# A change to a kernel

A Trainium2 kernel in raw Bass. Each change is traced through the code before it is run; then its result is given, and at the end why.

## The inputs

From the reference program:

~~~python
D_MODEL = 2048
BATCH = 1
SEQ = 256
DEPTH = 1
CTX_LEN = 256
GRID_W = 64
HEAD_DIM = 128
ATT_W = (3 * D_MODEL) // 4
N_Q_HEADS = ATT_W // HEAD_DIM
N_KV_HEADS = 4
Q_PER_KV = N_Q_HEADS // N_KV_HEADS
KV_W = N_KV_HEADS * HEAD_DIM
FNET_W = D_MODEL // 4
N_FNET_GROUPS = 4
FNET_GROUP = FNET_W // N_FNET_GROUPS
ROPE_THETA = 10000.0
ROPE_AXIS_DIM = HEAD_DIM // 2
ROPE_NFREQ = ROPE_AXIS_DIM // 2
Q_BLOCK = 128
EPS = 1e-6
OFF_Q = 0
OFF_K = OFF_Q + ATT_W
OFF_V = OFF_K + KV_W
OFF_ZA = OFF_V + KV_W
OFF_UB = OFF_ZA + ATT_W
OFF_ZB = OFF_UB + FNET_W
OFF_GA = OFF_ZB + FNET_W
OFF_GB = OFF_GA + D_MODEL
IN_W = OFF_GB + D_MODEL
R_ZA = 0
R_UB = OFF_UB - OFF_ZA
R_ZB = OFF_ZB - OFF_ZA
R_GA = OFF_GA - OFF_ZA
R_GB = OFF_GB - OFF_ZA
SB_HEADS = 16
SB_HEAD_DIM = 128
SB_BLOCK = 128
GDN_HEADS = 16
GDN_K_DIM = 128
GDN_V_DIM = 128
GDN_CONV = 4
GDN_CHUNK = 64
D_FF = -(-8 * D_MODEL // (3 * 256)) * 256
D_SB = SB_HEADS * SB_HEAD_DIM
D_GDN_K = GDN_HEADS * GDN_K_DIM
def setup_inputs(seed=0):
    out = dict(first_inputs(seed))
    for name, value in second_inputs(seed + 1).items():
        if name != "x":
            out[name + "_2"] = value
    return out
def setup_inputs(seed=0):
    import zlib
    import numpy as np
    out = dict(_drawn_inputs(seed))
    spreads = {}
    factors = {'ctx': 3.473,
     'b_ada': 8.0,
     'norm_g': 8.0,
     'q_norm_g': 8.0,
     'k_norm_g': 8.0,
     'final_g': 5.395,
     'b_mod_2': 2.756,
     'norm1_w_2': 8.0,
     'q_norm_w_2': 26.307,
     'k_norm_w_2': 28.749,
     'o_norm_w_2': 8.0,
     'norm2_w_2': 8.0}
    for name, (base, spread) in spreads.items():
        noise = np.random.default_rng([zlib.crc32(name.encode()), seed]).standard_normal(out[name].shape)
        drawn = base * np.exp(spread * noise) if base else spread * noise
        out[name] = __import__('jax').numpy.asarray(drawn.astype(out[name].dtype))
    for name, factor in factors.items():
        out[name] = (out[name] * factor).astype(out[name].dtype)
    return out
~~~

## The kernel

This version passes the check below. Parts that the changes do not touch are left out, as marked.

~~~python
from contextlib import ExitStack
import numpy as np
import concourse.bass as bass
from concourse import mybir
F32 = mybir.dt.float32
F32R = mybir.dt.float32r
ALU = mybir.AluOpType
ACT = mybir.ActivationFunctionType
AX = mybir.AxisListType
P = 128
D = 2048
T = 256
M = T // P
KT = D // P
W = 512
G4 = W // P
CK = 2
EPS = 1e-6
HD = 128
ATT = 1536
NKV = 4
# ... lines 22 to 31 left out
RAW = 6
HL = 3
# ... lines 34 to 37 left out
SBH = 2
ADA_TE = 8
# ... lines 40 to 43 left out
class Stripe:
    def __init__(self, phase, o, chunks, src, buf, k0, kind, dst=None):
        self.phase, self.o, self.chunks, self.src, self.buf, self.k0 = phase, o, chunks, src, buf, k0
        self.kind, self.dst = kind, dst
class Track:
    def __init__(self, eng, items):
        self.eng, self.items, self.steps, self.due = eng, list(items), None, None
    def run(self, beat):
        while True:
            if self.steps is None:
                if not self.items or self.items[0][0] > beat:
                    return
                self.base, steps, arg = self.items.pop(0)
                self.steps = steps(self.eng, arg)
                self.due = next(self.steps, None)
            if self.due is None:
                self.steps = None
                continue
            if self.base + self.due > beat:
                return
            self.due = next(self.steps, None)
class Chain:
    def __init__(self, eng, sem):
        self.eng, self.sem, self.n = eng, sem, 0
    def __call__(self, ins):
        self.n += 1
# ... lines 70 to 81 stand in the diff
            st.prev = evs[st.ev - 2] if st.ev >= 2 else None
            evs.append(st)
            if st.kind == "store":
                stores[st.slot] += 1
                st.sto = stores[st.slot]
                st.sn = sum(stores)
            else:
                res += 1
# ... lines 90 to 96 stand in the diff
        def sb(name, shape, dt=F32):
            return ctx.enter_context(nc.sbuf_tensor(name, shape, dt))
        sems = {}
        class Sems:
            def __getitem__(self, name):
                if name not in sems:
                    sems[name] = ctx.enter_context(nc.semaphore(name))
                return sems[name]
# ... lines 105 to 111 stand in the diff
        c.ident, c.upper, c.strict, c.levels = (consts[k] for k in ("ident", "upper", "strict", "levels"))
        c.mask, c.dft_d, c.dft_n, c.rope = (consts[k] for k in ("mask", "dft_d", "dft_n", "rope"))
        c.c_cols, c.b_ada, c.b_vec = (consts[k] for k in ("c_cols", "b_ada", "b_vec"))
        c.g1, c.g2, c.g3, c.q_g, c.k_g = (consts[k] for k in ("g1", "g2", "g3", "q_g", "k_g"))
        c.q2_g, c.k2_g, c.o_g, c.a_log, c.dt_bias = (consts[k] for k in ("q2_g", "k2_g", "o_g", "a_log", "dt_bias"))
        ones = sb("ones", [P, P])
        silu_c = sb("silu_c", [P, 3, KT])
        sc_tmp = sb("sc_tmp", [P, 3, KT])
        mod1 = sb("mod1", [P, 4 * ADA_TE, 2])
        modv = sb("modv", [P, 4 * (ADA_VE + 24)])
        A = sb("A", [P, 4, KT])
        stat = sb("stat", [P, 8])
        neghalf = sb("neghalf", [P, 32])
        qgs = sb("qgs", [P, HD])
        gd = sb("gd", [P, 8, M * NH2])
        b_hi = sb("b_hi", [P, KT, 2 * NH2], F32R)
        b_lo = sb("b_lo", [P, KT, 2 * NH2], F32R)
# ... lines 129 to 135 stand in the diff
        hT = [sb("hT_hi", [P, KT, T], F32R), sb("hT_lo", [P, KT, T], F32R)]
        ost = sb("ost", [P, 2, M, W])
        mraw = sb("mraw", [P, 2, CK, W])
        macc = sb("macc", [P, W])
        aff = sb("aff", [P, 2, W])
        norm_d = aff[:].rearrange("p k n -> p (k n)").rearrange("p (j t) -> p j t", t=T)
        sq_junk = aff[:, 1]
        with ExitStack() as one:
            fT = [one.enter_context(nc.sbuf_tensor("fT_hi", [P, 24, T], F32R)),
                  one.enter_context(nc.sbuf_tensor("fT_lo", [P, 24, T], F32R))]
            E = one.enter_context(nc.sbuf_tensor("E", [P, 4, D], F32))
        ff_sig, ff_row, mg_tmp = E[:, 0, 0:M * W], E[:, 1, 0:M * W], E[:, 1, M * W:]
        mg_gate = [E[:, 2 + h].rearrange("p (k m n) -> p k m n", k=2, m=M) for h in range(2)]
        ARENA = 48 * 256 + 4 * D
        arena = sb("arena", [P, ARENA])
        ba_rows = arena[0:2 * NH2, KT * T:KT * T + T]
        braw = arena[:, KT * T:KT * T + KT * 2 * NH2].rearrange("p (t n) -> p t n", t=KT)
        def carver(at=0):
# ... lines 154 to 164 left out
            return take
        def bank(b, n=512):
# ... lines 167 to 173 stand in the diff
        def cols_of(t, col):
# ... lines 175 to 186 stand in the diff
            stripe("in1", SC, tile_of(w_in, k * W), hT, 0, "store", cols_of(dram.p1, k * W))
        for k in range(4):
# ... lines 189 to 210 left out
        for k in range(4):
            st = stripe("dna", 2 * FA, tile_of(a["w_down_2"], k * W), fT, 0, "store", cols_of(dram.ya, k * W))
# ... lines 213 to 223 stand in the diff
        def wait(eng, sem, value):
            if value > 0:
                eng.wait_ge(sem, value)
        def landed(eng, st):
            eng.wait_ge(s[f"stored{st.slot}"], 16 * st.sto)
        def freed(eng, st):
# ... lines 230 to 232 left out
            elif st.kind == "rows":
                eng.wait_ge(s["res_mul"], st.res)
            elif st.kind == "mb":
                eng.wait_ge(s["mg_tmp"], st.mg + 1)
            else:
# ... lines 238 to 245 stand in the diff
        for j, (base, step) in enumerate(mod_from):
            base = max(base, max(sum_at, default=-1) + 1)
            for k in range(MC):
# ... lines 249 to 262 stand in the diff
            sp.dma_start(raw[:, slot], st.src(kc)).then_inc(s[f"raw{slot}"], 16)
        def load_mod(sp, beat):
            if beat in mod_at:
                j, mk = mod_at[beat]
                wait(sp, s["mod_ve"], j * KT + (mk - 1) * CK)
                sp.dma_start(mraw[:, mk % 2], MODS[j][0](mk)).then_inc(s[f"mraw{mk % 2}"], 16)
        def store(sp, st):
            if st.kind == "store":
                sp.wait_ge(s["ev_act"], st.sn)
                sp.wait_ge(s["ev_dve"], st.sn)
                sp.dma_start(st.dst, ost[:, st.slot]).then_inc(s[f"stored{st.slot}"], 16)
            elif st.phase == "dnb":
                sp.wait_ge(s["res"], st.res)
                sp.dma_start(mp(y_out[0])[:, :, st.o * W:(st.o + 1) * W], E[:, 0:2, st.o * W:(st.o + 1) * W]).then_inc(
                    s["out_st"], 16)
        def stream_sp(sp, items):
# ... lines 279 to 286 stand in the diff
                load_mod(sp, beat + 2)
                if beat - HL in ends:
                    store(sp, ends[beat - HL])
# ... lines 290 to 301 stand in the diff
                                    ALU.subtract).then_inc(s["lo"], 1)
        def staging(eng, st):
# ... lines 304 to 332 left out
                nc.vector.tensor_tensor(E[:, 0:2, cols], o, bm(E[:, 2, cols], M), ALU.mult).then_inc(s["res"], 1)
            else:
                nc.vector.tensor_tensor(E[:, 0:2, cols], E[:, 0:2, cols], o, ALU.add).then_inc(s["res"], 1)
# ... lines 336 to 387 left out
        def norm_hi_act(act, u, q):
            a_col, b_col = a_cols(2 + u)
# ... lines 390 to 400 left out
        def norm_lo_dve(dve, u, q):
            a_col, _ = a_cols(2 + u)
            for j in range(G4):
                kt = q * G4 + j
# ... lines 405 to 407 left out
        def stream_act(act, items, hooks):
            sides = [Track(act, l) for l in items]
            for n in range(HL):
                split_hi(act, n)
            for beat in range(CHUNKS):
                if beat + HL < CHUNKS:
                    split_hi(act, beat + HL)
                st = ends.get(beat)
                if st is not None:
                    if st.kind == "store":
                        evac(act, st, 0, lambda dst, src: nc.scalar.copy(dst, src), "ev_act")
                    elif st.kind == "rows":
# ... lines 420 to 425 stand in the diff
                    hooks[beat + 1](act)
        def stream_dve(dve, items, hooks):
            sides = [Track(dve, l) for l in items]
            for n in range(HL):
                split_lo(dve, n)
            for beat in range(CHUNKS):
                if beat in mod_at:
                    mod_dve(dve, *mod_at[beat])
                if beat + HL < CHUNKS:
                    split_lo(dve, beat + HL)
                st = ends.get(beat)
                if st is not None:
                    if st.kind == "store":
                        evac(dve, st, 1, lambda dst, src: nc.vector.tensor_copy(dst, src), "ev_dve")
                    elif st.kind == "rows":
# ... lines 441 to 447 stand in the diff
                if beat in sum_at:
                    j = sum_at[beat]
                    dve.wait_ge(s["mod_sum"], j + 1)
                    col = modv[:, j * G4:(j + 1) * G4]
                    nc.vector.tensor_reduce(col, bank(S[of_chunk[beat][0].idx - 1].bank).rearrange("p (j k) -> p j k", j=G4),
                                            AX.X, ALU.add).then_inc(s["mod_ev"], 1)
                    dve.wait_ge(s["mod_ev"], j + 1)
                    nc.vector.tensor_tensor(col, col, c.b_vec[:, j * G4:(j + 1) * G4], ALU.add).then_inc(s["mod_b"], 1)
# ... lines 456 to 461 stand in the diff
                pe.wait_ge(s["gT_lo"], (2 * kc + 1) // QPK + 1)
            if st.kind == "mb" and kc == 0:
                pe.wait_ge(s["fn_lo"], M)
            if st.phase == "out1":
                pe.wait_ge(s["ff_lo"], M * (kc // 2 + 1))
# ... lines 467 to 474 left out
            if st.phase == "dnb":
                pe.wait_ge(s["ff_lo"], M * (8 + FA + kc // 2 + 1))
        def stream_pe(pe, items, hooks):
            sides = [Track(pe, l) for l in items]
            summed = 0
            for n, (st, kc) in enumerate(of_chunk):
# ... lines 481 to 491 stand in the diff
                            x = st.buf[xp][:, st.k0 + kc * CK + t, m * P:(m + 1) * P]
                            pe.matmul(bank(st.bank + m), x, w_hi[:, n % HL, t],
                                      start=(kc == 0 and t == 0 and xp == 0), stop=False)
                pe.wait_ge(s["lo"], n + 1)
                for t in range(CK):
                    for m in range(M):
                        x = st.buf[0][:, st.k0 + kc * CK + t, m * P:(m + 1) * P]
                        mm = pe.matmul(bank(st.bank + m), x, w_lo[:, n % HL, t], start=False,
                                       stop=(kc == st.chunks - 1 and t == CK - 1))
                mm.then_inc(s["pe"], 1)
                if n in sum_at:
                    pe.wait_ge(s["mod_ve"], (sum_at[n] + 1) * KT)
                    last = S[st.idx - 1]
                    freed(pe, last)
                    for j in range(G4):
                        mm = pe.transpose(bank(last.bank)[:, j * P:(j + 1) * P], macc[:, j * P:(j + 1) * P], c.ident[:])
                    mm.then_inc(s["mod_sum"], 1)
                    summed = sum_at[n] + 1
                for side in sides:
                    side.run(n)
        def mod_dve(dve, j, mk):
            done = j * KT
            dve.wait_ge(s[f"mraw{mk % 2}"], 16 * (j * (MC // 2) + mk // 2 + 1))
            for t in range(CK):
                kt = mk * CK + t
                col = silu_c[:, MODS[j][1], kt:kt + 1]
                wait(dve, s["mod_ve"], done + kt)
                if kt == 0:
                    wait(dve, s["mod_sum"], j)
                    ins = nc.vector.tensor_scalar(macc[:], mraw[:, mk % 2, t], col, None, ALU.mult)
                else:
                    ins = nc.vector.scalar_tensor_tensor(macc[:], mraw[:, mk % 2, t], col, macc[:], ALU.mult,
# ... lines 524 to 598 left out
        def ep_dve(dve, st):
            f = st.f
            yield 0
            for m in range(M):
                dve.wait_ge(s["ff_hi"], 2 * f + m + 1)
                nc.vector.tensor_tensor(ep_to(st, 1, m), bank(4 + m).rearrange("p (j t) -> p j t", j=G4),
                                        ep_to(st, 0, m).bitcast(F32), ALU.subtract).then_inc(s["ff_lo"], 1)
        for phase in ("ab1", "ab2", "ffa", "ffb"):
# ... lines 607 to 688 stand in the diff
        fg = a["final_g"].rearrange("(o d) -> o d", o=1).to_broadcast([P, D])
# ... lines 690 to 703 left out
        def load_rows(sp, name, m):
            for nm, mm, slot, src in LOADS:
                if (nm, mm) == (name, m):
                    sp.dma_start(row_at(slot), src(m)).then_inc(s[f"row{slot}"], 16)
        def loaded(eng, name, m, slot):
            n = next(k for k, (nm, mm, sl, _) in enumerate(LOADS) if (nm, mm, sl) == (name, m, slot))
            eng.wait_ge(s[f"row{slot}"], 16 * sum(l[2] == slot for l in LOADS[:n + 1]))
        R_AT = {("x", 0): 0, ("x", 1): 1, ("ctx", 0): 2, ("ctx", 1): 3, ("r1a", 0): 4, ("r1a", 1): 5, ("r1b", 0): 6,
                ("r1b", 1): 7, ("r2", 0): 8, ("r2", 1): 9}
        def square_act(act, key, src, junk):
            r = R_AT[key]
            wait(act, s["rms_ss"], r)
            nc.scalar.activation(junk, src, ACT.Square, accum_out=stat[:, r % 2:r % 2 + 1]).then_inc(s["rms_ss"], 1)
        def mean_dve(dve, key):
            r = R_AT[key]
            dve.wait_ge(s["rms_ss"], r + 1)
            nc.vector.tensor_scalar(stat[:, 2 + r % 2:3 + r % 2], stat[:, r % 2:r % 2 + 1], 1.0 / D, EPS, ALU.mult,
                                    ALU.add).then_inc(s["rms_ms"], 1)
            dve.wait_ge(s["rms_rs"], r + 1)
            return stat[:, 4 + r % 2:5 + r % 2]
# ... lines 724 to 728 left out
        def gate_row_dve(no, col, base=False):
            def steps(dve, i):
                dve.wait_ge(s["mod_b"], col // 4 + 4)
                for g in range(4):
# ... lines 733 to 735 left out
                    for j in range(G4):
                        ins = nc.vector.tensor_scalar(aff[:, g % 2, j * P:(j + 1) * P], c.ident[:],
# ... lines 738 to 786 left out
        at = Bag()
        at.e1, at.p, at.pT, at.o = take(6 * HD), take(2, 512), take(2, 512), take(M, QPK, HD)
        at.qT, at.kT, at.v, at.z = take(QPK * T), take(2 * T), take(4, HD), take(M, QPK, HD)
        at.ss, at.ms, at.rs, at.mx, at.sm, at.rr = take(16), take(16), take(16), take(8), take(8), take(8)
# ... lines 791 to 797 stand in the diff
            landed(sp, S[2 + 2 * i])
            landed(sp, S[3 + 2 * i])
            wait(sp, s["at_q"], 2 * i)
            sp.dma_start(at.qk[:, 0:6].rearrange("p (m n) d -> p m (n d)", m=M),
                         mp(dram.p1)[:, :, 2 * W * i:2 * W * i + QPK * HD]).then_inc(s["at_ld"], 16)
# ... lines 803 to 811 left out
        def bc(v, n):
            return v.unsqueeze(2).to_broadcast([P, v.shape[1], n])
        def bm(v, n):
            return v.unsqueeze(1).to_broadcast([P, n, v.shape[1]])
# ... lines 816 to 956 left out
        fn.u = at.qk.rearrange("p r d -> p (r d)")[:, 0:M * W].rearrange("p (m n) -> p m n", m=M)
# ... lines 958 to 964 stand in the diff
            landed(sp, S[11])
            sp.wait_ge(s["at_q"], 2 * NKV)
            sp.dma_start(fn.u, mp(dram.p1)[:, :, OFF_UB:OFF_UB + W]).then_inc(s["fn_ld"], 16)
            sp.dma_start(fn.z.rearrange("p (m n) -> p m n", m=M), mp(dram.p1)[:, :, OFF_ZB:OFF_ZB + W]).then_inc(
# ... lines 969 to 1033 left out
        BETA, LOGG, GC, GE, EGC, KDEC, BEG, GTMP = range(8)
# ... lines 1035 to 1448 left out
                GQ.done(q.tensor_tensor(grs, gms, neghalf[:, 0:16], ALU.pow), "rs")
# ... lines 1450 to 1516 left out
        def ob_pe(pe, k):
            yield 0
            m, q = divmod(k, G4)
            loaded(pe, "ob", m, 4 + m)
# ... lines 1521 to 1530 stand in the diff
            for m in range(M):
                tr_pe(pe, T_AT["oa"] + M * q + m, row_at(4 + m)[:, q * W:(q + 1) * W])
# ... lines 1533 to 1543 stand in the diff
            SA.after(dve, i, "sq")
            SV.done(vec.tensor_scalar(bms, bss, 1.0 / HD, EPS, ALU.mult, ALU.add), "ms")
# ... lines 1546 to 1558 left out
            SV.done(vec.scalar_tensor_tensor(bs, bz, 0.0, bl, ALU.max, ALU.add), "sp")
            SV.after(dve, i, "sp")
            for h in range(SBH):
                for lo, hi in ((0, P), (P, ZW)):
                    rev = slice(hi - 1, lo - 1 if lo else None, -1)
                    ins = vec.tensor_tensor_scan(bw[:, h, rev], bs[:, h, rev], zero[:, 0:hi - lo], 0.0, ALU.add,
# ... lines 1565 to 1577 left out
        def sb_act(act, i):
            A_ = nc.scalar
# ... lines 1580 to 1602 left out
        def sb_pe(pe, i):
            row = lambda k, m, h: (k * M + m) * SBH + h
# ... lines 1605 to 1632 left out
                                       stop=(n == m))
# ... lines 1634 to 1642 stand in the diff
        def gates_sp(sp, t):
# ... lines 1644 to 1648 left out
                sp.wait_ge(s["sb_st"], 16 * SB_TURNS)
# ... lines 1650 to 1661 stand in the diff
            for st in turns_of("ab1"):
                items.append((st.n0 - 3 if st.turn < 2 else st.n0 - 2,
# ... lines 1664 to 1680 left out
        def _(pool):
# ... lines 1682 to 1698 left out
            for m in range(M):
                pool.dma_start(rows(dram.h2, m), E[:, m]).then_inc(s["r_st"], 16)
        @block.scalar
        def _(act):
            chain = Chain(act, s["act_chain"])
# ... lines 1704 to 1724 stand in the diff
            def norm_h2(act):
# ... lines 1726 to 1744 left out
            sbs = [(SB_AT[j], sb_act, j) for j in range(SB_TURNS)] + [(OA_AT[q], oa_act, q) for q in range(G4)]
# ... lines 1746 to 1752 stand in the diff
            vec = nc.vector
# ... lines 1754 to 1782 stand in the diff
                    norm_scale_dve(dve, 0, q)
                for q in range(2):
                    norm_lo_dve(dve, 0, q)
            def norm_h2(dve):
# ... lines 1787 to 1810 left out
            sbs = [(SB_AT[j], sb_dve, j) for j in range(SB_TURNS)] + [(OA_AT[q], oa_dve, q) for q in range(G4)]
# ... lines 1812 to 1831 stand in the diff
            def norm_h2(pe):
# ... lines 1833 to 1842 left out
            sbs = [(SB_AT[j], sb_pe, j) for j in range(SB_TURNS)] + [(OA_AT[q], oa_pe, q) for q in range(G4)]
# ... lines 1844 to 1850 stand in the diff
    ident = np.eye(P, dtype=f)
# ... lines 1852 to 1869 left out
    row, col = (t // grid).astype(f), (t % grid).astype(f)
# ... lines 1871 to 1873 left out
    return dict(ident=ident, upper=upper, strict=strict, levels=np.stack(levels, 1), mask=mask,
                dft_d=dft_d.astype(f), dft_n=dft_n.astype(f), rope=rope.astype(f))
def layouts(v):
# ... lines 1877 to 1880 left out
    return dict(c_cols=np.stack([cols(v["c"]), cols(v["c_ctx"]), cols(v["c_2"])], 1),
                b_ada=cols(v["b_ada"][0, :2 * D]),
                b_vec=np.concatenate([cols(v["b_ada"][0, 2 * D:]), cols(v["b_mod_2"][0])], 1),
                g1=cols(v["norm_g"][0]), g2=cols(v["norm1_w_2"][0]), g3=cols(v["norm2_w_2"][0]),
                q_g=rep(v["q_norm_g"]), k_g=rep(v["k_norm_g"]), q2_g=rep(v["q_norm_w_2"]), k2_g=rep(v["k_norm_w_2"]),
# ... lines 1886 to 1888 left out
def kernel(**inputs):
# ... lines 1890 to 1896 left out
    def put(key, arr):
        arr = _np.ascontiguousarray(arr)
        arrays[f"in_{key}"] = arr
        aps[key] = nc.dram_tensor(f"in_{key}", arr.shape, _mybir.dt.from_np(arr.dtype), kind="ExternalInput").ap()
# ... lines 1901 to 1906 left out
        elif name not in ("w_in", "w_in_2"):
# ... lines 1908 to 1922 left out
    dram = Bag()
    dram.consts = [(k, list(v.shape)) for k, v in small.items()]
    def scratch(name, cols):
        return nc.dram_tensor("scratch_" + name, [T, cols], F32, kind="Internal").ap()
    dram.pc, dram.p1, dram.p2 = scratch("pc", 2 * NKV * HD), scratch("p1", IN1), scratch("p2", IN2)
    dram.ya, dram.yb, dram.x2 = (scratch(n, D) for n in ("ya", "yb", "x2"))
    dram.oa, dram.ob, dram.h2 = (scratch(n, D) for n in ("oa", "ob", "h2"))
# ... lines 1930 to 1933 left out
~~~

## The check

Each version is built for the chip and then run in the instruction-level simulator with its race detector on. The run must end, and the outputs must be finite and agree with the reference within bounds. A version can fail by a data race, a semaphore race, a deadlock, NaN or inf, wrong values, a read of memory that it has not written, or a refusal by the build. The simulator fills memory that was never written with NaN and refuses most reads of bytes that still belong to an earlier tile.

## Change 1, to the kernel above

~~~diff
--- before.py
+++ after.py
@@ -70,12 +70,10 @@
         ins.then_inc(self.sem, 1)
         self.eng.wait_ge(self.sem, self.n)
 def plan(stripes):
-    n = f = mg = res = 0
+    f = mg = res = 0
     evs, stores = [], [0, 0]
     for idx, st in enumerate(stripes):
-        st.idx, st.bank, st.n0 = idx, 2 * (idx % 2), n
-        n += st.chunks
-        st.end = n
+        st.idx, st.bank = idx, 4 if idx == 2 else 2 * (idx % 2)
         st.f, st.mg = f, mg
         if st.kind in ("store", "rows"):
             st.ev, st.slot = len(evs), len(evs) % 2
@@ -90,7 +88,12 @@
                 st.res = res
         f += st.kind in ("up", "mb", "mp")
         mg += st.kind in ("mb", "mp")
-    return n
+def number(order):
+    for n, (st, kc) in enumerate(order):
+        if kc == 0:
+            st.n0 = n
+        if kc == st.chunks - 1:
+            st.end = n + 1
 def program(nc, a, y_out, dram):
     ctx = ExitStack()
     with ctx:
@@ -105,7 +108,8 @@
         s = Sems()
         ps = ctx.enter_context(nc.psum_tensor("ps", [P, 8, 512], F32))
         consts = {}
-        NCONST = 16 * (len(dram.consts) - 1)
+        EARLY = ("ident", "b_ada", "g1")
+        NCONST = 16 * (len(dram.consts) - 1 - len(EARLY))
         for name, shape in dram.consts:
             consts[name] = sb("c_" + name, shape)
         c = Bag()
@@ -129,7 +133,7 @@
         nss = sb("nss", [P, 2, M, 4])
         nms = sb("nms", [P, 2 * M])
         nrs = sb("nrs", [P, 2 * M])
-        sb("pad", [P, 64])
+        sT = sb("sT", [P, KT, 4], F32R)
         raw = sb("raw", [P, RAW, CK, W])
         w_hi = sb("w_hi", [P, HL, CK, W], F32R)
         w_lo = sb("w_lo", [P, HL, CK, W], F32R)
@@ -167,7 +171,7 @@
             return ps[:, b, 0:n]
         def pair(b):
             return ps[:, b:b + 2, :].rearrange("p b n -> p (b n)")
-        T_AT = {n: 8 * k for k, n in enumerate(("x", "ctx", "ob", "oa"))}
+        T_AT = {n: 8 * k for k, n in enumerate(("ob", "oa"))}
         w_ada, w_mod, w_in, w_in2 = a["w_ada"], a["w_mod_2"], a["w_in"], a["w_in_2"]
         def tile_of(w, col, row0=0):
             return lambda k: w[col // W, row0 // (CK * P) + k].rearrange("p (t n) -> p t n", t=CK)
@@ -175,12 +179,14 @@
             return t.rearrange("(m p) n -> p m n", p=P)[:, :, col:col + W]
         SC = KT // CK
         S = []
-        at_chunk = {}
         def stripe(phase, chunks, src, buf, k0, kind, dst=None):
             o = sum(st.phase == phase for st in S)
-            at_chunk.setdefault(phase, sum(st.chunks for st in S))
             S.append(Stripe(phase, o, chunks, src, buf, k0, kind, dst))
             return S[-1]
+        ADS = []
+        for k in range(ADA_TE):
+            ADS.append(Stripe("ada", k, SC, tile_of(w_ada, k % 2 * D + k // 2 * W), None, 0, "ada"))
+            ADS[-1].idx = k
         for k in range(2):
             stripe("ctx", SC, tile_of(a["w_kv"], k * W), fT, 0, "store", cols_of(dram.pc, k * W))
         for k in range(IN1 // W):
@@ -213,11 +219,22 @@
         gate_up("ffb", FA, FB)
         for k in range(4):
             st = stripe("dnb", 2 * FB, tile_of(a["w_down_2"], k * W, FA * W), fT, 0, "rows")
-        CHUNKS = plan(S)
-        of_chunk = [(st, kc) for st in S for kc in range(st.chunks)]
-        ends = {st.end - 1: st for st in S}
+        plan(S)
+        def whole(stripes):
+            return [(st, kc) for st in stripes for kc in range(st.chunks)]
+        def quarter(b):
+            return [(st, 2 * b + k) for st in S[:3] for k in range(2)]
+        of_chunk = whole(ADS[:3]) + quarter(0) + whole(ADS[3:5]) + quarter(1) + whole(ADS[5:]) + quarter(2) + quarter(3)
+        P0 = len(of_chunk)
+        of_chunk += whole(S[3:])
+        CHUNKS = len(of_chunk)
+        number(of_chunk)
+        ends = {st.end - 1: st for st in ADS + S}
+        at_chunk = {}
+        for st in S:
+            at_chunk.setdefault(st.phase, st.n0)
         B = at_chunk["in2"]
-        RING0 = ADA_TE * SC
+        C0 = P0 - 24
         MC = SC
         def turns_of(phase):
             return [st for st in S if st.phase == phase and st.kind in ("gate", "ma", "mp")]
@@ -238,8 +255,8 @@
                 eng.wait_ge(s["ff_ev"], 2 * st.f + 1 + (st.kind == "up"))
         MODS = [(tile_of(w_ada, 2 * D + j * W), 0) for j in range(ADA_VE)] + [(tile_of(w_mod, j * W), 2) for j in range(24)]
         FFB = at_chunk["ffa"]
-        mod_from = [(0, 2), (14, 2), (28, 2), (42, 3), (62, 3), (82, 3), (102, 3), (122, 3), (146, 2), (162, 2), (178, 2),
-                    (194, 2)]
+        mod_from = [(C0 + at, step) for at, step in ((24, 2), (38, 2), (52, 3), (72, 3), (92, 3), (112, 3), (132, 3),
+                                                     (152, 2), (166, 2), (180, 2), (194, 2), (206, 2))]
         mod_from += [(B + at, 2) for at in (2, 18, 54, 95, 136, 177, 204, 222, 240, 258, 276, 294)]
         mod_from += [(FFB + at, 2) for at in (4, 24, 44, 64)]
         mod_at, sum_at = {}, {}
@@ -249,14 +266,12 @@
                 beat = base + (3 * step * (k // 2)) // 2 + k % 2
                 mod_at[beat] = (j, k)
             beat += 2
-            while not (of_chunk[beat][0].idx >= 1 and 3 <= of_chunk[beat][1] < of_chunk[beat][0].chunks - 1):
+            while not (of_chunk[beat][0].idx >= 4 and 3 <= of_chunk[beat][1] < of_chunk[beat][0].chunks - 1):
                 beat += 1
             sum_at[beat] = j
         def load_chunk(sp, n):
-            slot = (RING0 + n) % RAW
-            if n < RAW:
-                sp.wait_ge(s["ada_pe"], RING0 - RAW + 1 + n)
-            else:
+            slot = n % RAW
+            if n >= RAW:
                 sp.wait_ge(s["hi"], n - RAW + 1)
                 sp.wait_ge(s["lo"], n - RAW + 1)
             st, kc = of_chunk[n]
@@ -279,8 +294,12 @@
             sides = [Track(sp, l) for l in items]
             for n in range(RAW):
                 load_chunk(sp, n)
-            for beat in range(2):
-                load_mod(sp, beat)
+            for name in ("x", "ctx"):
+                for m in range(M):
+                    load_rows(sp, name, m)
+            for name, _ in dram.consts:
+                if name not in EARLY + ("c_cols",):
+                    sp.dma_start(consts[name][:], a["c_" + name]).then_inc(s["consts"], 16)
             for beat in range(CHUNKS + HL):
                 if beat + RAW < CHUNKS:
                     load_chunk(sp, beat + RAW)
@@ -290,12 +309,12 @@
                 for side in sides:
                     side.run(beat)
         def split_hi(act, n):
-            use, slot = divmod(RING0 + n, RAW)
+            use, slot = divmod(n, RAW)
             act.wait_ge(s[f"raw{slot}"], 16 * (use + 1))
             wait(act, s["pe"], n - HL + 1)
             nc.scalar.copy(w_hi[:, n % HL], raw[:, slot]).then_inc(s["hi"], 1)
         def split_lo(dve, n):
-            slot = (RING0 + n) % RAW
+            slot = n % RAW
             dve.wait_ge(s["hi"], n + 1)
             wait(dve, s["pe"], n - HL + 1)
             nc.vector.tensor_tensor(w_lo[:, n % HL], raw[:, slot], w_hi[:, n % HL].bitcast(F32),
@@ -420,6 +439,8 @@
                         square_rows(act, st)
                     elif st.kind == "gate":
                         ff_gate_act(act, st)
+                    elif st.kind == "ada":
+                        ada_row_act(act, st)
                 for side in sides:
                     side.run(beat)
                 if beat + 1 in hooks:
@@ -441,7 +462,7 @@
                         add_rows(dve, st)
                     elif st.kind in ("gate", "up"):
                         ff_dve(dve, st)
-                    else:
+                    elif st.kind != "ada":
                         merge_dve(dve, st)
                 for side in sides:
                     side.run(beat)
@@ -456,6 +477,14 @@
                 if beat + 1 in hooks:
                     hooks[beat + 1](dve)
         def operands(pe, st, kc):
+            if st.phase == "ada":
+                pe.wait_ge(s["sT"], 2)
+                return
+            if st.idx < 3:
+                pe.wait_ge(s["pr_lo"], 4 * (kc // 2) + 2 * (st.phase == "in1") + kc % 2 + 1)
+                if kc == 0:
+                    pe.wait_ge(s["stg_a"], 8)
+                    pe.wait_ge(s["stg_d"], 8)
             if st.phase in ("in2", "ffa") and st.o == 0:
                 pe.wait_ge(s["n_lo"], KT * (st.phase == "ffa") + CK * (kc + 1))
             if st.kind == "ma":
@@ -481,11 +510,25 @@
                 if n in hooks:
                     hooks[n](pe)
                 if kc == 0:
-                    if st.idx >= 2:
+                    if st.phase == "ada":
+                        wait(pe, s["ad_mod"], st.idx - 1)
+                    elif st.idx >= 3:
                         freed(pe, S[st.idx - 2])
                     wait(pe, s["mod_ev"], summed)
                 operands(pe, st, kc)
                 pe.wait_ge(s["hi"], n + 1)
+                if st.phase == "ada":
+                    for t in range(CK):
+                        pe.matmul(ada_out(st.idx), sT[:, kc * CK + t], w_hi[:, n % HL, t], start=(kc == 0 and t == 0),
+                                  stop=False)
+                    pe.wait_ge(s["lo"], n + 1)
+                    for t in range(CK):
+                        mm = pe.matmul(ada_out(st.idx), sT[:, kc * CK + t], w_lo[:, n % HL, t], start=False,
+                                       stop=(kc == st.chunks - 1 and t == CK - 1))
+                    mm.then_inc(s["pe"], 1)
+                    for side in sides:
+                        side.run(n)
+                    continue
                 for xp in range(2):
                     for t in range(CK):
                         for m in range(M):
@@ -607,82 +650,114 @@
             for t, st in enumerate(turns_of(phase)):
                 st.turn = t
                 st.done = S[st.idx + (st.kind != "mp")].end
-        ada_row = arena[0:2, 0:2 * D]
-        def ada_load(sp, i):
-            for k in range(MC):
-                n = i * MC + k
-                wait(sp, s["ada_pe"], n - RAW + 1)
-                sp.dma_start(raw[:, n % RAW], tile_of(w_ada, i * W)(k)).then_inc(s[f"raw{n % RAW}"], 16)
-        def ada_pe(pe):
-            pe.wait_ge(s["silu"], 1)
-            def pair_of_stripes(i):
+        xsT = [arena[:, k * KT * T:(k + 1) * KT * T].rearrange("p (t n) -> p t n", n=T) for k in range(2)]
+        ada_row = arena[0:4, 2 * KT * T:2 * KT * T + 2 * W].rearrange("p (k n) -> p k n", k=2)
+        sel = stat[0:4, 6:8]
+        def ada_out(i):
+            return ps[0:4, 6 + i % 2, :]
+        def stage_of(g):
+            return g // 4, 1 - g // 2 % 2, g % 2
+        def stage_to(g):
+            q, k, m = stage_of(g)
+            return xsT[k][:, G4 * q:G4 * (q + 1), m * P:(m + 1) * P], bank(g % 4).rearrange("p (j t) -> p j t", j=G4)
+        def stage_pe(pe, g):
+            yield 0
+            q, k, m = stage_of(g)
+            if g == 0:
+                pe.wait_ge(s["consts0"], 16 * len(EARLY))
+                pe.wait_ge(s["n_dve"], 2 * M)
+            if g >= 4:
+                pe.wait_ge(s["stg_d"] if m else s["stg_a"], g // 2 - 1)
+            for j in range(G4):
+                mm = pe.transpose(bank(g % 4)[:, j * P:(j + 1) * P], E[:, 2 * k + m, q * W + j * P:q * W + (j + 1) * P],
+                                  c.ident[:])
+            mm.then_inc(s["stg_pe"], 1)
+        def stage_act(act, g):
+            yield 0
+            act.wait_ge(s["stg_pe"], g + 1)
+            nc.scalar.copy(*stage_to(g)).then_inc(s["stg_a"], 1)
+        def stage_dve(dve, g):
+            yield 0
+            dve.wait_ge(s["stg_pe"], g + 1)
+            nc.vector.tensor_copy(*stage_to(g)).then_inc(s["stg_d"], 1)
+        def ada_row_act(act, st):
+            act.wait_ge(s["pe"], st.end)
+            wait(act, s["ad_col"], st.idx - 1)
+            nc.scalar.copy(ada_row[:, st.idx % 2], ada_out(st.idx)).then_inc(s["ad_row"], 1)
+        def ada_col_pe(pe, i):
+            yield 0
+            pe.wait_ge(s["ad_row"], i + 1)
+            pe.wait_ge(s["sel"], 1)
+            for j in range(G4):
+                mm = pe.matmul(bank(6 + i % 2)[:, 2 * j:2 * j + 2], ada_row[:, i % 2, j * P:(j + 1) * P], sel, start=True,
+                               stop=True)
+            mm.then_inc(s["ad_col"], 1)
+        def prep_no(b, k):
+            return 2 * b + 1 - k
+        def prep_tiles(k, b, h=None):
+            at = slice(G4 * b, G4 * (b + 1)) if h is None else slice(G4 * b + 2 * h, G4 * b + 2 * h + 2)
+            return xsT[k][:, at], (hT, fT)[k][0][:, at], (hT, fT)[k][1][:, at]
+        def prep_affine_dve(dve, b, k):
+            a_col, b_col = a_cols(k)
+            dve.wait_ge(s["stg_a"], prep_no(b, k) + 1)
+            dve.wait_ge(s["stg_d"], prep_no(b, k) + 1)
+            for kt in range(G4 * b, G4 * (b + 1)):
+                ins = nc.vector.tensor_scalar(xsT[k][:, kt], xsT[k][:, kt], a_col[:, kt:kt + 1], b_col[:, kt:kt + 1],
+                                              ALU.mult, ALU.add)
+            ins.then_inc(s["pr_aff"], 1)
+        def prep_act(act, b):
+            for k in (1, 0):
+                yield 1 - k
+                act.wait_ge(s["pr_aff"], prep_no(b, k) + 1)
                 for h in range(2):
-                    wait(pe, s["ada_row"], 2 * i)
-                    for k in range(MC):
-                        use, slot = divmod((2 * i + h) * MC + k, RAW)
-                        pe.wait_ge(s[f"raw{slot}"], 16 * (use + 1))
-                        for t in range(CK):
-                            mm = pe.matmul(ps[0:2, h, :], silu_c[:, 0:2, k * CK + t], raw[:, slot, t],
-                                           start=(k == 0 and t == 0), stop=(k == MC - 1 and t == CK - 1))
-                        mm.then_inc(s["ada_pe"], 1)
-            for i in range(ADA_TE // 2):
-                pair_of_stripes(i)
-            pe.wait_ge(s["consts"], NCONST)
-            pe.wait_ge(s["ada_row"], ADA_TE)
-            for n in range(4 * ADA_TE):
-                mm = pe.transpose(bank(0)[:, 2 * n:2 * n + 2], ada_row[:, n * P:(n + 1) * P], c.ident[0:2, 0:2])
-            mm.then_inc(s["ada_t"], 1)
-        def ada_act(act):
-            for i in range(ADA_TE // 2):
-                for h in range(2):
-                    act.wait_ge(s["ada_pe"], MC * (2 * i + h + 1))
-                    nc.scalar.copy(ada_row[:, (2 * i + h) * W:(2 * i + h + 1) * W], ps[0:2, h, :]).then_inc(s["ada_row"], 1)
+                    src, hi, _ = prep_tiles(k, b, h)
+                    nc.scalar.copy(hi, src).then_inc(s["pr_hi"], 1)
+        def prep_lo_dve(dve, b, k):
+            for h in range(2):
+                src, hi, lo = prep_tiles(k, b, h)
+                dve.wait_ge(s["pr_hi"], 2 * prep_no(b, k) + h + 1)
+                nc.vector.tensor_tensor(lo, src, hi.bitcast(F32), ALU.subtract).then_inc(s["pr_lo"], 1)
+        def ada_mod_dve(dve, i):
+            yield 0
+            b, k = divmod(i, 2)
+            dve.wait_ge(s["ad_col"], i + 1)
+            if i == 0:
+                dve.wait_ge(s["consts0"], 16 * len(EARLY))
+            at = slice(KT * k + G4 * b, KT * k + G4 * (b + 1))
+            nc.vector.tensor_tensor(mod1[:, at], bank(6 + i % 2, 2 * G4).rearrange("p (n k) -> p n k", k=2),
+                                    bc(c.b_ada[:, at], 2), ALU.add).then_inc(s["ad_mod"], 1)
+            if k == 1:
+                dve.wait_ge(s["ad_mod"], i + 1)
+                nc.vector.scalar_tensor_tensor(A[:, 0:2, G4 * b:G4 * (b + 1)], mod1[:, at].rearrange("p n k -> p k n"), 1.0,
+                                               bm(c.g1[:, G4 * b:G4 * (b + 1)], 2), ALU.add, ALU.mult).then_inc(
+                    s["ad_a"], 1)
+                dve.wait_ge(s["ad_a"], b + 1)
+                prep_affine_dve(dve, b, 1)
+                yield 1
+                prep_affine_dve(dve, b, 0)
+                yield 2
+                prep_lo_dve(dve, b, 1)
+                yield 3
+                prep_lo_dve(dve, b, 0)
         def tr_pe(pe, g, rows):
             wait(pe, s["t_lo"], g - 1)
             for j in range(G4):
                 mm = pe.transpose(bank(4 + g % 2)[:, j * P:(j + 1) * P], rows[:, j * P:(j + 1) * P], c.ident[:])
             mm.then_inc(s["t_pe"], 1)
-        def tr_src(g, scaled):
-            v = aff[:, g % 2] if scaled else bank(4 + g % 2)
-            return v.rearrange("p (j t) -> p j t", j=G4)
+        def tr_src(g):
+            return bank(4 + g % 2).rearrange("p (j t) -> p j t", j=G4)
         def tr_dst(buf, name, g):
             m, q = divmod(g - T_AT[name], 4)
             if name == "oa":
                 q, m = divmod(g - T_AT[name], M)
             return buf[:, q * G4:(q + 1) * G4, m * P:(m + 1) * P]
-        def tr_act(act, name, g, buf, scaled):
-            act.wait_ge(s["t_aff"] if scaled else s["t_pe"], (aff_no(name, g) if scaled else g) + 1)
-            nc.scalar.copy(tr_dst(buf[0], name, g), tr_src(g, scaled)).then_inc(s["t_hi"], 1)
-        def aff_no(name, g):
-            return g - T_AT[name] + 8 * ("x", "ctx").index(name)
-        def tr_dve_affine(dve, name, g, a_col, b_col):
-            dve.wait_ge(s["t_pe"], g + 1)
-            wait(dve, s["t_lo"], g - 1)
-            q = (g - T_AT[name]) % 4
-            for j in range(G4):
-                kt = q * G4 + j
-                ins = nc.vector.tensor_scalar(aff[:, g % 2, j * P:(j + 1) * P],
-                                              bank(4 + g % 2)[:, j * P:(j + 1) * P],
-                                              a_col[:, kt:kt + 1], b_col[:, kt:kt + 1], ALU.mult, ALU.add)
-            ins.then_inc(s["t_aff"], 1)
-        def tr_dve_lo(dve, name, g, buf, scaled):
+        def tr_act(act, name, g, buf):
+            act.wait_ge(s["t_pe"], g + 1)
+            nc.scalar.copy(tr_dst(buf[0], name, g), tr_src(g)).then_inc(s["t_hi"], 1)
+        def tr_dve_lo(dve, name, g, buf):
             dve.wait_ge(s["t_hi"], g + 1)
-            nc.vector.tensor_tensor(tr_dst(buf[1], name, g), tr_src(g, scaled),
-                                    tr_dst(buf[0], name, g).bitcast(F32), ALU.subtract).then_inc(s["t_lo"], 1)
-        def tr_rows_act(act, name, m, buf, scaled):
-            for g in range(T_AT[name] + 4 * m, T_AT[name] + 4 * m + 4):
-                tr_act(act, name, g, buf, scaled)
-        def tr_rows_dve(dve, name, m, buf, ab=None):
-            g0 = T_AT[name] + 4 * m
-            if ab is not None:
-                tr_dve_affine(dve, name, g0, *ab)
-            for g in range(g0, g0 + 4):
-                if ab is not None and g + 1 < g0 + 4:
-                    tr_dve_affine(dve, name, g + 1, *ab)
-                tr_dve_lo(dve, name, g, buf, ab is not None)
-        def tr_rows_pe(pe, name, m, rows):
-            for q in range(4):
-                tr_pe(pe, T_AT[name] + 4 * m + q, rows[:, q * W:(q + 1) * W])
+            nc.vector.tensor_tensor(tr_dst(buf[1], name, g), tr_src(g), tr_dst(buf[0], name, g).bitcast(F32),
+                                    ALU.subtract).then_inc(s["t_lo"], 1)
         def rows(t, m, col=0):
             return t[m * P:(m + 1) * P, col:col + D]
         x_in, ctx_in = a["x"][0], a["ctx"][0]
@@ -791,7 +866,7 @@
         at.qk, at.t1, at.t2 = take(10, HD), take(10, HD), take(8, HD)
         def mp(t):
             return t.rearrange("(m p) n -> p m n", p=P)
-        AT_AT = [38 + 27 * u for u in range(NKV)]
+        AT_AT = [C0 + 38 + 27 * u for u in range(NKV)]
         PAIRS = (12, 17, 22)
         def attn_qk_sp(sp, i):
             yield 0
@@ -958,7 +1033,7 @@
         fn.z, fn.uT = at.t1.rearrange("p r d -> p (r d)")[:, 0:M * W], at.t2.rearrange("p r d -> p (r d)")
         fn.a = at_flat[:, 0:2048].rearrange("p (t s n) -> p t s n", t=2, s=2)
         fn.sig, fn.y = at_flat[:, 2048:3072], at_flat[:, 3072:4096]
-        FN_AT = 148
+        FN_AT = C0 + 148
         def fnet_sp(sp, i):
             yield 0
             landed(sp, S[10])
@@ -1521,10 +1596,10 @@
             tr_pe(pe, T_AT["ob"] + k, row_at(4 + m)[:, q * W:(q + 1) * W])
         def ob_act(act, k):
             yield 0
-            tr_act(act, "ob", T_AT["ob"] + k, fT, False)
+            tr_act(act, "ob", T_AT["ob"] + k, fT)
         def ob_dve(dve, k):
             yield 0
-            tr_dve_lo(dve, "ob", T_AT["ob"] + k, fT, False)
+            tr_dve_lo(dve, "ob", T_AT["ob"] + k, fT)
         def oa_pe(pe, q):
             yield 0
             pe.wait_ge(s["oa_ld"], 32 * (q + 1))
@@ -1533,11 +1608,11 @@
         def oa_act(act, q):
             yield 0
             for m in range(M):
-                tr_act(act, "oa", T_AT["oa"] + M * q + m, hT, False)
+                tr_act(act, "oa", T_AT["oa"] + M * q + m, hT)
         def oa_dve(dve, q):
             yield 0
             for m in range(M):
-                tr_dve_lo(dve, "oa", T_AT["oa"] + M * q + m, hT, False)
+                tr_dve_lo(dve, "oa", T_AT["oa"] + M * q + m, hT)
         def sb_dve(dve, i):
             vec = nc.vector
             yield 1
@@ -1634,9 +1709,6 @@
             SP_.done(mm, "o")
         def a_cols(k):
             return (A[:, k], mod1[:, 0:KT, k]) if k < 2 else (A[:, k], modv[:, 4 * (ADA_VE + (0, 12)[k - 2]):][:, 0:KT])
-        def norm_act(act, key, src, junk, ready):
-            ready(act)
-            square_act(act, key, src, junk)
         OUT1, AB2, OUT2, DNB = (at_chunk[k] for k in ("out1", "ab2", "out2", "dnb"))
         TURNS = [st for phase in ("ab1", "ab2", "ffa", "ffb") for st in turns_of(phase)]
         MERGES = turns_of("ab1") + turns_of("ab2")
@@ -1650,12 +1722,6 @@
         block = ctx.enter_context(nc.Block())
         @block.sync
         def _(sp):
-            ada_load(sp, 0)
-            for name in ("x", "ctx"):
-                for m in range(M):
-                    load_rows(sp, name, m)
-            for i in range(1, ADA_TE):
-                ada_load(sp, i)
             items = [(AT_AT[u] - 2 if u == 0 else AT_AT[u - 1] + 14, attn_qk_sp, u) for u in range(NKV)]
             items += [(AT_AT[u] - 2 if u == 0 else AT_AT[u - 1] + 30, attn_vz_sp, u) for u in range(NKV)]
             items += [(AT_AT[NKV - 1] + 14, fnet_sp, 0)]
@@ -1704,21 +1770,24 @@
             junk = ost[:].rearrange("p a m n -> p (a m n)")
             A_ = nc.scalar
             act.dma_start(c.c_cols[:], a["c_c_cols"]).then_inc(s["c_cols"], 16)
-            for name, _ in dram.consts:
-                if name != "c_cols":
-                    act.dma_start(consts[name][:], a["c_" + name]).then_inc(s["consts"], 16)
+            for name in EARLY:
+                act.dma_start(consts[name][:], a["c_" + name]).then_inc(s["consts0"], 16)
             act.wait_ge(s["c_cols"], 16)
             A_.activation(sc_tmp[:], c.c_cols[:], ACT.Sigmoid).then_inc(s["silu_sig"], 1)
-            for m in range(M):
-                norm_act(act, ("x", m), E[:, m], junk, lambda e, m=m: loaded(e, "x", m, m))
-            ada_act(act)
-            act.wait_ge(s["consts"], NCONST)
-            for m in range(M):
-                tr_rows_act(act, "x", m, hT, True)
-            for m in range(M):
-                norm_act(act, ("ctx", m), E[:, 2 + m], junk, lambda e, m=m: loaded(e, "ctx", m, 2 + m))
-            for m in range(M):
-                tr_rows_act(act, "ctx", m, fT, True)
+            act.wait_ge(s["silu"], 1)
+            A_.copy(sT[:, :, 0:2], silu_c[:, 0:2].rearrange("p k t -> p t k")).then_inc(s["sT"], 1)
+            def first_squares(act, r):
+                yield 0
+                name, m = ("x", "ctx")[r // 2], r % 2
+                row = m if name == "x" else 2 + m
+                loaded(act, name, m, row)
+                square_act(act, (name, m), E[:, row], junk)
+            def constants_act(act, i):
+                yield 0
+                act.wait_ge(s["consts"], NCONST)
+            first = [(2, first_squares, r) for r in range(4)] + [(5 + g, stage_act, g) for g in range(0, 16, 2)]
+            first += [(24, constants_act, 0)]
+            preps = [(ADS[2 * b + 1].end, prep_act, b) for b in range(4)]
             def norm_x1(act):
                 for q in range(2):
                     norm_hi_act(act, 0, q)
@@ -1746,7 +1815,7 @@
             items += sorted(sbs, key=lambda item: item[0])
             items += [(OUT2, gate_row_act(1), 0), (FFB, norm_rest, 1), (FFB + 5, h2_stored, 0), (DNB, gate_row_act(2), 0)]
             turns = [(st.n0, merge_sig_act, st) for st in MERGES] + [(st.done + 1, ep_act, st) for st in TURNS]
-            stream_act(act, [items, sorted(turns, key=lambda item: item[0])], {B: norm_x1, FFB: norm_h2})
+            stream_act(act, [first, preps, items, sorted(turns, key=lambda item: item[0])], {B: norm_x1, FFB: norm_h2})
         @block.vector
         def _(dve):
             chain = Chain(dve, s["dve_chain"])
@@ -1754,29 +1823,24 @@
             dve.wait_ge(s["silu_sig"], 1)
             dve.wait_ge(s["c_cols"], 16)
             vec.tensor_tensor(silu_c[:], sc_tmp[:], c.c_cols[:], ALU.mult).then_inc(s["silu"], 1)
-            dve.wait_ge(s["consts"], NCONST)
-            vec.tensor_scalar(qgs[:], c.q_g[:], HD ** -0.5, None, ALU.mult)
-            def scaled(key, src, dst, sem=None):
-                rs = mean_dve(dve, key)
-                ins = vec.tensor_scalar(dst, src, rs, None, ALU.mult)
-                if sem:
-                    ins.then_inc(s[sem], 1)
-                else:
-                    chain(ins)
-            for m in range(M):
-                scaled(("x", m), E[:, m], E[:, m], "n_dve")
-            dve.wait_ge(s["ada_t"], 1)
-            chain(vec.tensor_tensor(mod1[:], bank(0, 8 * ADA_TE).rearrange("p (n k) -> p n k", k=2),
-                                    bc(c.b_ada[:], 2), ALU.add))
-            for k in range(2):
-                ins = vec.scalar_tensor_tensor(A[:, k], mod1[:, KT:2 * KT, k], 1.0, c.g1[:], ALU.add, ALU.mult)
-            chain(ins)
-            for m in range(M):
-                tr_rows_dve(dve, "x", m, hT, a_cols(0))
-            for m in range(M):
-                scaled(("ctx", m), E[:, 2 + m], E[:, 2 + m], "n_dve")
-            for m in range(M):
-                tr_rows_dve(dve, "ctx", m, fT, a_cols(1))
+            dve.wait_ge(s["sT"], 1)
+            vec.tensor_tensor(sT[:, :, 2:4], silu_c[:, 0:2].rearrange("p k t -> p t k"), sT[:, :, 0:2].bitcast(F32),
+                              ALU.subtract).then_inc(s["sT"], 1)
+            dve.wait_ge(s["consts0"], 16 * len(EARLY))
+            vec.tensor_tensor(sel, c.ident[0:4, 0:2], c.ident[0:4, 2:4], ALU.add).then_inc(s["sel"], 1)
+            def first_scale(dve, r):
+                yield 0
+                name, m = ("x", "ctx")[r // 2], r % 2
+                row = E[:, r]
+                rs = mean_dve(dve, (name, m))
+                vec.tensor_scalar(row, row, rs, None, ALU.mult).then_inc(s["n_dve"], 1)
+            def constants_dve(dve, i):
+                yield 0
+                dve.wait_ge(s["consts"], NCONST)
+                vec.tensor_scalar(qgs[:], c.q_g[:], HD ** -0.5, None, ALU.mult)
+            first = [(2, first_scale, r) for r in range(4)] + [(5 + g, stage_dve, g) for g in range(1, 16, 2)]
+            first += [(24, constants_dve, 0)]
+            adas = [(ADS[i].end, ada_mod_dve, i) for i in range(ADA_TE)]
             def norm_x1(dve):
                 norm_stat_dve(dve, 0)
                 for q in range(4):
@@ -1812,20 +1876,15 @@
             items += [(SB_AT[0], sb_zero, 0)] + sorted(sbs, key=lambda item: item[0])
             items += [(OUT2, gate_row_dve(1, 4 * (ADA_VE + 8)), 0), (OUT2 + 6, norm_col, 1), (FFB, norm_rest, 1), (DNB, gate_row_dve(2, 4 * (ADA_VE + 20), base=True), 0)]
             turns = [(st.n0, merge_b_dve, st) for st in turns_of("ab2")] + [(st.done + 1, ep_dve, st) for st in TURNS]
-            stream_dve(dve, [items, sorted(turns, key=lambda item: item[0])], {B: norm_x1, FFB: norm_h2})
+            stream_dve(dve, [first, adas, items, sorted(turns, key=lambda item: item[0])], {B: norm_x1, FFB: norm_h2})
         @block.tensor
         def _(pe):
-            ada_pe(pe)
-            pe.wait_ge(s["pool_set"], 2)
-            norms = iter(range(1, 100))
-            def first_pe(name, m, src):
-                pe.wait_ge(s["n_dve"], next(norms))
-                tr_rows_pe(pe, name, m, src)
-            for m in range(M):
-                first_pe("x", m, E[:, m])
-            for m in range(M):
-                first_pe("ctx", m, E[:, 2 + m])
-            pe.wait_ge(s["t_lo"], T_AT["ob"])
+            def constants_pe(pe, i):
+                yield 0
+                pe.wait_ge(s["pool_set"], 2)
+                pe.wait_ge(s["consts"], NCONST)
+            first = [(5 + g, stage_pe, g) for g in range(16)] + [(24, constants_pe, 0)]
+            adas = [(ADS[i].end, ada_col_pe, i) for i in range(ADA_TE)]
             def norm_x1(pe):
                 for q in range(2):
                     norm_pe(pe, 0, q)
@@ -1844,7 +1903,7 @@
             items += sorted(sbs, key=lambda item: item[0])
             items += [(OUT2, gate_row_pe(1), 0), (FFB, norm_rest, 1), (DNB, gate_row_pe(2), 0)]
             turns = [(st.done + 1, ep_pe, st) for st in TURNS]
-            stream_pe(pe, [items, turns], {B: norm_x1, FFB: norm_h2})
+            stream_pe(pe, [first, adas, items, turns], {B: norm_x1, FFB: norm_h2})
 def constants():
     f = np.float32
     i = np.arange(P)
~~~

### Trace

1. Hunks in order.
   - `plan` stops numbering and gives stripe 2 bank 4. `number` fills `n0` and `end` from an interleaved order.
   - `EARLY` constants move to `consts0`; `sT` replaces `pad`.
   - `ADS` stripes join the chunk ring, and `RING0` goes.
   - `C0` shifts `mod_from`, `AT_AT` and `FN_AT`; `sum_at` now needs `idx >= 4`.
   - `load_chunk`, `stream_sp`, `split_hi` and `split_lo` run from chunk 0.
   - `stream_act` and `stream_dve` get an ada kind. `operands` and `stream_pe` get ada and first-three branches.
   - The ada and transpose helpers become `stage_*`, `ada_col_pe`, `prep_*` and `ada_mod_dve`, on `xsT` and `ada_row` in `arena`, `sel` in `stat`, and banks 0-3, 6 and 7.
   - `tr_*` loses scaling. The prologues of ACT, DVE and PE mostly become tracks.

2. Chunk order. `whole(ADS[:3])` is 0-23, quarter 0 is 24-29, `ADS[3:5]` is 30-45, quarter 1 is 46-51, `ADS[5:]` is 52-75, and quarters 2 and 3 are 76-87. Thus `P0` = 88 and `C0` = 64. Ends of ADS: 8, 16, 24, 38, 46, 60, 68, 76. Ends of S[0..2]: 84, 86, 88. The old first 24 chunks held those three stripes, so the shift of 64 is consistent with B.

3. Do banks collide between stripes? S[0] uses 0,1; S[1] uses 2,3; S[2] uses 4,5. S[3] takes bank 2 after `freed(pe, S[1])`. S[4] takes bank 0 after `freed(pe, S[2])`, whose evacuation follows S[0]'s in both evacuating streams. Ada uses 6 and 7. The first mod sum: j = 0 ends at beat 98, plus 2 is 100, which is S[4] with kc 4, so its transposes go to bank 2 of S[3] after `freed`. No conflict.

4. Can the start deadlock? SP issues six chunks, then rows and constants, then continues. PE at n = 5 enters `stage_pe` and needs `n_dve` 4, made by DVE at beat 2 from squares ACT makes at beat 2. Neither needs PE past chunk 2 at that point. `ada_col_pe` 0 runs at n = 8 and needs `ad_row` 1, which ACT makes at beat 7. At n = 82 PE needs `pr_lo` 13, which DVE makes at beat 78 after `split_lo(81)`, needing `pe` 79. No cycle in the printed lines.

5. Is the split of the silu vector right? `sT` columns 0:2 are the rounded values, 2:4 the remainders. `ada_out` is [4, 512]. `sel` is ident[0:4,0:2] + ident[0:4,2:4], so column 0 adds rows 0 and 2 and column 1 adds rows 1 and 3. Output column pairs fill `2*j:2*j+2` for four j, and `mod1` slice `KT*k + 4b` matches stripe i = 2b+k. Values correct.

6. Who owns the bytes of `xsT`? `xsT[k]` is `arena[:, k*4096:(k+1)*4096]`, and `ada_row` is `arena[0:4, 8192:9216]`. `arena` is allocated after `with ExitStack() as one:` has closed, and that block allocated `fT_hi` and `fT_lo` at 24*256 = 6144 words each and `E` at 4*2048 = 8192. `ARENA = 48 * 256 + 4 * D` is 20480 words, exactly the sum. Could they be separate? fT and E are 80 KiB per partition and arena another 80 KiB. hT adds 32 KiB, raw 24 KiB, w_hi and w_lo 24 KiB, and ost, mraw, macc and aff 22 KiB: 262 KiB before constants, against the 224 KiB active that the Trainium skill's SBUF page gives. So arena reuses the released bytes: `fT_hi` is arena words 0-6143, `fT_lo` 6144-12287, `E` 12288-20479.

7. Does the old code keep these apart? The old `ada_row` at arena 0-4095 was read by the transposes, then the ctx transpose filled fT afterwards behind `ada_t`. `braw` starts at word 4096, past tile 15 of `fT_hi`. The layout depends on that sharing.

8. Do the new tiles respect it? For k = 1 the destination is `fT[0][:, at]`. At b = 0, h = 0 this is `fT_hi` tiles 0-1, arena words 0-511. `xsT[0]` tiles 0-1 are also words 0-511 and hold the staged x for k = 0.
   - ACT, `prep_act` base 16, k = 1: `act.wait_ge(s["pr_aff"], 1)`, then `nc.scalar.copy(hi, src)` writes words 0-511, then 512-1023.
   - DVE, `ada_mod_dve` i = 1, base 16: `prep_affine_dve(dve, 0, 1)` raises `pr_aff` to 1, and at beat 17 `prep_affine_dve(dve, 0, 0)` reads and writes `xsT[0]` tiles 0-3, words 0-1023.
   - The DVE call waits only on `stg_a` and `stg_d` at 2. In between, `split_lo(20)` waits on `hi` 21 and `pe` 18. ACT issues `split_hi(20)` at beat 17, after the prep copies of beat 16 if its track runs there.

9. Does that `hi` wait order the pair? At DVE beat 17, `split_lo(20)` waits `hi >= 21`, and ACT raises it with the copy of chunk 20 after the prep copies on its strict FIFO. That may order the ACT writes before the DVE affine. Unless the simulator refuses that read, the affine then takes fT_hi's ctx values as x, rewrites them in place, and PE's ctx operand is replaced too. The step-8 pair is therefore possibly ordered, yet wrong.

10. Do other overlaps lack even that? `prep_lo_dve(dve, 0, 1)` at beat 18 writes `fT_lo` tiles 0-3, words 6144-7167, which are `xsT[1]` tiles 8-11, staged at g = 8, 9 (beats 13, 14). Block 2 then uses destroyed data. For k = 1, DVE's `lo` at beat 18 also computes `src - hi` with `hi` words already altered by the affine of beat 17.
    - Staging against prep: g = 8 is an ACT copy at beat 13; DVE's overwrite at 18 follows `pr_hi`, so it is ordered.
    - Block 2: `prep_lo_dve(dve, 2, 1)` writes `fT_lo` tiles 8-11, words 8192-9215, exactly `ada_row`. This is DVE beat 62, after `ADS[5].end` = 60. ACT writes `ada_row` for idx 6 at beat 67 and PE reads it; row 5 was read before `ad_col` 6. ACT's idx 6 and 7 rows, and `ada_row` for 6, land on partitions 0-3 of the `fT_lo` operand that PE reads at 76-79. Ordered by the streams, but corrupting.

11. Is any pair unordered? ACT's k = 0 hi copy of block 0 at beat 17 reads `xsT[0]` tiles 0-3 after `pr_aff` 2, ordered. Within quarter 0, PE reads `fT_hi` tiles 0-3 after the preps. The overlaps mostly have chunk semaphores between them, since each neighbouring beat exchanges `hi`, `lo` and `pe`. At block 1, the `split_hi`/`split_lo` chain again spans the beat. So the likely result is clobbered operands, unless the simulator refuses the read first.

12. Are those values finite? All words involved were written with finite data. Ctx keys and values and the x projection would be computed from overwritten tiles, well beyond rounding. The surest finding is wrong values; a reported race is the close alternative, because the beat-17 pair rests on an incidental `hi` wait. The forecast is finite but wrong outputs.

Verdict before the run: it gives wrong values (chance of passing: 5 in 100).

### Result

The version failed with a data race.

~~~text
RaceCondition: Single-core race (core 0)
WRITE(stat) without proper synchronization with prior op READ(stat) which is DVE instruction #10, but this WRITE is only synchronized with DVE instructions through #6.
Prior Instruction I-8084 : DVE TensorScalarPtr wait:S[rms_ss]>=1 out=[dt.float32@stat_set+2:[[8, 128], [1, 1]]] in=[dt.float32@stat_set:[[8, 128], [1, 1]], 0.00048828125, 0.000001] op0=AluOpType.mult reverse0=False op1=AluOpType.add reverse1=False apply_transpose=False is_tensor_scalar_addr=False is_scalar_tensor_tensor=False is_tensor_tensor_scan=False negate_second_output=False  update:S[rms_ms]++1
Current Instruction I-3966 : ACT Activation wait:S[rms_ss]>=2 out=[dt.float32@ost_set:[[2048, 128], [1, 2048]], dt.float32@stat_set:[[8, 128], [1, 1]]] in=[dt.float32@E_set+4096:[[8192, 128], [1, 2048]], 0, 1, 0] func=ActivationFunctionType.Square  update:S[rms_ss]++1
~~~

## Trying a fix

ACT's Square of E+4096, which waits `rms_ss` >= 2, is `first_squares` r = 2. It overwrites `stat` column 0. DVE instruction #10, waiting `rms_ss` >= 1, is `mean_dve` r = 0 reading that column; ACT is ordered only through DVE #6. `square_act` waits only for earlier squares. Queueing four squares at beat 2 removed the x work between reuses. A repair can wait for mean r-2; r = 3 has the same slip. Only these calls changed, so the wait goes there.

Steps 6, 8 and 10 also hold: `xsT` and `ada_row` alias `fT`. Each transposed block fits its own source bytes in `E`, already read by PE, and `aff` lost its early users. Splitting preparation by m makes every chunk need both `pr_lo` increments.

~~~diff
--- before.py
+++ after.py
@@ -482,5 +482,5 @@
                 return
             if st.idx < 3:
-                pe.wait_ge(s["pr_lo"], 4 * (kc // 2) + 2 * (st.phase == "in1") + kc % 2 + 1)
+                pe.wait_ge(s["pr_lo"], 4 * (kc // 2) + 2 * (st.phase == "in1") + 2)
                 if kc == 0:
                     pe.wait_ge(s["stg_a"], 8)
@@ -651,6 +651,5 @@
                 st.turn = t
                 st.done = S[st.idx + (st.kind != "mp")].end
-        xsT = [arena[:, k * KT * T:(k + 1) * KT * T].rearrange("p (t n) -> p t n", n=T) for k in range(2)]
-        ada_row = arena[0:4, 2 * KT * T:2 * KT * T + 2 * W].rearrange("p (k n) -> p k n", k=2)
+        ada_row = aff[0:4, :, :]
         sel = stat[0:4, 6:8]
         def ada_out(i):
@@ -660,5 +659,5 @@
         def stage_to(g):
             q, k, m = stage_of(g)
-            return xsT[k][:, G4 * q:G4 * (q + 1), m * P:(m + 1) * P], bank(g % 4).rearrange("p (j t) -> p j t", j=G4)
+            return prep_tiles(k, q, m)[0], bank(g % 4).rearrange("p (j t) -> p j t", j=G4)
         def stage_pe(pe, g):
             yield 0
@@ -695,7 +694,8 @@
         def prep_no(b, k):
             return 2 * b + 1 - k
-        def prep_tiles(k, b, h=None):
-            at = slice(G4 * b, G4 * (b + 1)) if h is None else slice(G4 * b + 2 * h, G4 * b + 2 * h + 2)
-            return xsT[k][:, at], (hT, fT)[k][0][:, at], (hT, fT)[k][1][:, at]
+        def prep_tiles(k, b, m):
+            at, cols = slice(G4 * b, G4 * (b + 1)), slice(m * P, (m + 1) * P)
+            src = E[:, 2 * k + m, b * W:(b + 1) * W].rearrange("p (j t) -> p j t", j=G4)
+            return src, (hT, fT)[k][0][:, at, cols], (hT, fT)[k][1][:, at, cols]
         def prep_affine_dve(dve, b, k):
             a_col, b_col = a_cols(k)
@@ -703,6 +703,6 @@
             dve.wait_ge(s["stg_d"], prep_no(b, k) + 1)
             for kt in range(G4 * b, G4 * (b + 1)):
-                ins = nc.vector.tensor_scalar(xsT[k][:, kt], xsT[k][:, kt], a_col[:, kt:kt + 1], b_col[:, kt:kt + 1],
-                                              ALU.mult, ALU.add)
+                x = E[:, 2 * k:2 * k + 2, kt * P:(kt + 1) * P]
+                ins = nc.vector.tensor_scalar(x, x, a_col[:, kt:kt + 1], b_col[:, kt:kt + 1], ALU.mult, ALU.add)
             ins.then_inc(s["pr_aff"], 1)
         def prep_act(act, b):
@@ -1782,4 +1782,5 @@
                 row = m if name == "x" else 2 + m
                 loaded(act, name, m, row)
+                wait(act, s["rms_ms"], r - 1)
                 square_act(act, (name, m), E[:, row], junk)
             def constants_act(act, i):
~~~

Waiting `rms_ms` 1 and 2 orders squares 2 and 3 after the means that read their columns; DVE reaches these means without needing the later squares. `stg_pe` protects each source block before transposed data replaces it, and `fT` no longer destroys staged data. Both `pr_lo` increments come in one DVE step, so the larger count adds no cycle. Likely risks are left-out users of `E` or `aff` in the early beats, and faults elsewhere in this large reordering. Chance of passing: 66 in 100.

The patched version deadlocked.

~~~text
DeadlockException: Deadlock detected!
simulate(): machine quiescent with 21 timeline(s) still parked — deadlock:
  core 0 I-10099: parked on SemWait { wait: SyncWait { sync_type: semaphore, id: 201, ant_name: Some("n_d"), wait_mode: sem_ge_imm, wait_value: Some(1), wait_reg: None }, receive_overhead_ns: 7 }
  core 0 I-10101: parked on DeviceAcquire { device: Engine { engine: DVE, component: WAIT_STAGE }, role: OTHER, parts: DeviceParts { mask: 65535, mode: 0 } }
  core 0 I-10103: parked on DeviceAcquire { device: Engine { engine: DVE, component: WAIT_STAGE }, role: OTHER, parts: DeviceParts { mask: 65535, mode: 0 } }
  core 0 I-10105: parked on DeviceAcquire { device: Engine { engine: DVE, component: WAIT_STAGE }, role: OTHER, parts: DeviceParts { mask: 65535, mode: 0 } }
[cut]
~~~

### A second try, on top of the first

The stat race is gone, and a fault it hid, or one the patch brought, now shows; the output is cut before the parked ACT and PE entries. DVE is parked on `n_d` >= 1, with its next instructions held in the wait stage. No printed line raises `n_d`; it likely belongs to the left-out part of `norm_lo_dve`, first called in the hook at B, with a producer on another engine. What changed relative to that hook is `mod_from`: its last job moved from 194 to C0 + 206. The eighth load follows ten beats later and its sum at least two more, so at C0 + 218 or later, against 206 or later before. A left-out wait may need that job by its old place. The repair packs the early jobs and keeps the last four at their old relative bases.

~~~diff
--- before.py
+++ after.py
@@ -256,6 +256,6 @@
         MODS = [(tile_of(w_ada, 2 * D + j * W), 0) for j in range(ADA_VE)] + [(tile_of(w_mod, j * W), 2) for j in range(24)]
         FFB = at_chunk["ffa"]
-        mod_from = [(C0 + at, step) for at, step in ((24, 2), (38, 2), (52, 3), (72, 3), (92, 3), (112, 3), (132, 3),
-                                                     (152, 2), (166, 2), (180, 2), (194, 2), (206, 2))]
+        mod_from = [(C0 + at, step) for at, step in ((24, 2), (38, 2), (52, 2), (66, 2), (80, 2), (96, 3), (112, 3),
+                                                     (132, 2), (146, 2), (162, 2), (178, 2), (194, 2))]
         mod_from += [(B + at, 2) for at in (2, 18, 54, 95, 136, 177, 204, 222, 240, 258, 276, 294)]
         mod_from += [(FFB + at, 2) for at in (4, 24, 44, 64)]
~~~

All twelve jobs remain, and the last four regain their old distance from the attention and merge work, so a wait at B that depends on the last sum is met as in the passing kernel. The packing adds no count and no memory. The weak point is the diagnosis: the producer of `n_d` is not printed and the parked ACT and PE entries are cut, so a different left-out wait may hold the machine and the same deadlock may return. Chance of passing: 12 in 100.

The patched version passed the check.

The run confirms the two tries together; the patched version was not run on a chip. Only `mod_from` changed between them, so the deadlock hung on the jobs' bases and steps, but no run shows which left-out wait was unmet: that part is a guess. The `rms_ms` wait cures the race. The moves to `E` and `aff` are not proven alone. The change's later spacing of the mod jobs is given up, and so is starting the first chunk of a block after one `pr_lo` increment.

## Why change 1 failed

The deciding rule comes from the message and the code: ACT may overwrite a `stat` column only when DVE's earlier read is ordered before it, and a count of ACT's own squares does not give that. In the earlier kernel both x transposes stood before the ctx squares. `tr_act` waited on `t_aff`, which DVE raised after both x means.

The Trainium skill's overview says that engines run in parallel and synchronize only through semaphores, so a late DVE could take the ctx sum as x's on a chip. The r = 1 square between them makes that less likely in time, not ordered (not run).

The second rule is that of in-order streams: a result has to be produced ahead of the place where another stream waits for it, unless the producer can still get there. The kernel's earlier `mod_from` table kept that order and, by inference, that of the change did not, since new bases and steps alone removed the deadlock. Which wait it was rests on left-out lines.

The trace in hindsight. Step 4 visited the place: "squares ACT makes at beat 2". It tested only for deadlock and never asked who still reads the `stat` column that r = 2 overwrites. Step 11's "each neighbouring beat exchanges `hi`, `lo` and `pe`" assumed cover for everything, but the four squares inside one beat wait on no count that DVE raises, and `pe` lags by `HL` chunks.

The deadlock was missed too. Step 3 took the first mod sum alone and only for its bank; the later bases were not compared with the old ones plus `C0`. Step 2 found the shift of 64 consistent, yet the last five bases, 152 to 206, are not the old 122 to 194, nor those shifted by one amount.

Steps 6 to 10 found another fault whose arithmetic recounts correctly: `xsT` and `ada_row` share words with fT. No run shows its effect, and the patched version does not have it. Step 9's "may order" was too weak: the beat-16 copies precede `split_hi(20)`, so `hi` 21 does order them. Step 12 ranked this corruption first and a race on the beat-17 pair second; it never considered the beat-2 race that was reported.

To carry over. When a serial prologue becomes back-to-back tracks, check that each write to an alternating statistics column is ordered after the column's previous reader, directly or through other waits. A wait on the writer's own count does not give that order; a removed block may have given it. When a schedule is shifted, compare its last entries as well as its first with the old ones.
